# A change to a kernel

A Trainium2 kernel in Tile. Each change is traced through the code before it is run; then its result is given, and at the end why.

## The reference

~~~python
import numpy as np
def setup_inputs():
    batch, m, k, n = 16, 512, 512, 512
    return {
        "a": np.random.randn(batch, k, m).astype(np.float32),
        "b": np.random.randn(batch, n, k).astype(np.float32),
    }
def reference(a: np.ndarray, b: np.ndarray) -> np.ndarray:
    return np.matmul(a.transpose(0, 2, 1), b.transpose(0, 2, 1)).astype(np.float32)
import numpy as _np_drawn
_drawn = setup_inputs
def setup_inputs():
    _np_drawn.random.seed(27415084)
    return _drawn()
~~~

## The kernel

This version passes the check below.

~~~python
from contextlib import ExitStack
import concourse.bass as bass
import concourse.tile as tile
from concourse import bass_utils, mybir
from concourse.masks import make_identity
from concourse._compat import with_exitstack
@with_exitstack
def kernel_body(
    ctx: ExitStack,
    tc: tile.TileContext,
    a: bass.AP,
    b: bass.AP,
    out: bass.AP,
):
    nc = tc.nc
    P = 128
    B, K, M = a.shape
    _, N, _ = b.shape
    KO = K // P
    KJ = KO // 2
    MO = M // P
    NO = N // P
    assert B % 2 == 0
    f32 = mybir.dt.float32
    cdt = mybir.dt.bfloat16
    a_v = a.rearrange("b (ki ko) m -> b ki ko m", ko=KO)
    b_v = b.rearrange("b (ni no) k -> b ni no k", no=NO)
    out_v = out.rearrange("b (mi mo) n -> b mi mo n", mo=MO)
    LOADS = 4
    OUTS = 7
    LAG = 5
    with tc.tile_critical():
        sb = lambda name, shape, dt: ctx.enter_context(nc.sbuf_tensor(name, shape, dt))
        ps = lambda name, shape, dt: ctx.enter_context(nc.psum_tensor(name, shape, dt))
        sem = lambda name: ctx.enter_context(nc.semaphore(name))
        a_sb = [sb(f"a_sb{s}", [P, KO, M], f32) for s in range(LOADS)]
        b_sb = [sb(f"b_sb{s}", [P, NO, K], f32) for s in range(LOADS)]
        o_sb = [sb(f"o_sb{s}", [P, MO, N], f32) for s in range(OUTS)]
        a_bf = [sb(f"a_bf{s}", [P, KO, M], cdt) for s in range(2)]
        b_bf = [sb(f"b_bf{s}", [P, NO, K], cdt) for s in range(2)]
        bt_sb = [sb(f"bt_sb{s}", [P, KJ, N], f32) for s in range(2)]
        identity = sb("identity", [P, P], f32)
        bt_ps = [ps(f"bt_ps{s}", [P, KJ, NO, P], f32) for s in range(2)]
        o_ps = [ps(f"o_ps{s}", [P, N], f32) for s in range(MO)]
        a_in = [sem(f"a_in{s}") for s in range(LOADS)]
        b_in = [sem(f"b_in{s}") for s in range(LOADS)]
        o_out = [sem(f"o_out{s}") for s in range(OUTS)]
        turned = sem("turned")
        summed = sem("summed")
        id_go = sem("id_go")
        bc_go = sem("bc_go")
        bt_go = sem("bt_go")
        ac_go = sem("ac_go")
        oa_go = sem("oa_go")
        od_go = sem("od_go")
        def transposes(pe, x, y):
            w = b_bf[x][:].bitcast(f32).rearrange("p no (pk j) -> p no j pk", j=KJ)
            for j in range(KJ):
                for no in range(NO):
                    last = pe.transpose(bt_ps[y][:, j, no, :], w[:, no, j, :], identity[:])
            last.then_inc(turned, 1)
        def take(pe, s):
            pe.wait_ge(s, 1).then_inc(s, -1)
        def matmuls(pe, x, y, waits):
            a_r = a_bf[x][:].rearrange("p rk (pm rm) -> p rk rm pm", rm=MO)
            bt_h = bt_sb[y][:].bitcast(cdt).rearrange("p j (n h) -> p j h n", h=2)
            for rm in range(MO):
                waits(rm)
                for rk in range(KO):
                    last = pe.matmul(
                        o_ps[rm][:],
                        a_r[:, rk, rm, :],
                        bt_h[:, rk // 2, rk % 2, :],
                        start=(rk == 0),
                        stop=(rk == KO - 1),
                    )
                last.then_inc(summed, 1)
        with nc.Block() as block:
            @block.sync
            def _(sp):
                for i in range(B + LAG):
                    s, use = i % LOADS, i // LOADS
                    if i < B:
                        if use:
                            sp.wait_ge(turned, i - LOADS + 1)
                        sp.dma_start(b_sb[s][:], b_v[i]).then_inc(b_in[s], 16)
                        if use:
                            sp.wait_ge(summed, MO * (i - LOADS) + 1)
                        sp.dma_start(a_sb[s][:], a_v[i]).then_inc(a_in[s], 16)
                    j = i - LAG
                    if j >= 0:
                        if j + 1 < B:
                            sp.wait_ge(summed, MO * (j + 2))
                        else:
                            sp.wait_ge(oa_go, 4)
                            sp.wait_ge(od_go, 4)
                        sp.dma_start(out_v[j], o_sb[j % OUTS][:]).then_inc(o_out[j % OUTS], 16)
                for s in range(OUTS):
                    sp.wait_ge(o_out[s], 16 * len(range(s, B, OUTS)))
            @block.gpsimd
            def _(pool):
                pool.memset(identity[:], 0.0).then_inc(id_go, 1)
                pool.wait_ge(id_go, 1)
                pool.affine_select(
                    out=identity[:],
                    in_=identity[:],
                    compare_op=mybir.AluOpType.not_equal,
                    fill=1.0,
                    base=0,
                    pattern=[[-1, P]],
                    channel_multiplier=1,
                ).then_inc(id_go, 1)
            @block.vector
            def _(dve):
                def cast(i):
                    dve.wait_ge(b_in[i % LOADS], 16 * (i // LOADS + 1))
                    dve.tensor_copy(b_bf[i % 2][:], b_sb[i % LOADS][:]).then_inc(bc_go, 1)
                def turn(i):
                    dve.wait_ge(turned, i + 1)
                    dve.tensor_copy(
                        bt_sb[i % 2][:].rearrange("p j (ni no) -> p j ni no", no=NO),
                        bt_ps[i % 2][:].rearrange("p j no ni -> p j ni no"),
                    ).then_inc(bt_go, 1)
                cast(0)
                cast(1)
                turn(0)
                for i in range(B):
                    if i + 1 < B:
                        turn(i + 1)
                    if i >= OUTS:
                        dve.wait_ge(o_out[i % OUTS], 16 * (i // OUTS))
                    for rm in (0, 2):
                        dve.wait_ge(summed, MO * i + rm + 1)
                        dve.tensor_copy(o_sb[i % OUTS][:, rm, :], o_ps[rm][:]).then_inc(od_go, 1)
                        if rm == 0 and i + 2 < B:
                            cast(i + 2)
            @block.scalar
            def _(act):
                def cast(i):
                    act.wait_ge(a_in[i % LOADS], 16 * (i // LOADS + 1))
                    act.copy(a_bf[i % 2][:], a_sb[i % LOADS][:]).then_inc(ac_go, 1)
                cast(0)
                for i in range(B):
                    if i + 1 < B:
                        cast(i + 1)
                    if i >= OUTS:
                        act.wait_ge(o_out[i % OUTS], 16 * (i // OUTS))
                    for rm in (1, 3):
                        act.wait_ge(summed, MO * i + rm + 1)
                        act.copy(o_sb[i % OUTS][:, rm, :], o_ps[rm][:]).then_inc(oa_go, 1)
            @block.tensor
            def _(pe):
                def steady(rm):
                    take(pe, (od_go, oa_go)[rm % 2])
                def first(rm):
                    pass
                def last(rm):
                    pe.wait_ge((od_go, oa_go)[rm % 2], 1 + rm // 2)
                def multiply(x, y, waits):
                    take(pe, bt_go)
                    take(pe, ac_go)
                    matmuls(pe, x, y, waits)
                def turn(x):
                    take(pe, bc_go)
                    transposes(pe, x, x)
                pe.wait_ge(id_go, 2)
                turn(0)
                turn(1)
                multiply(0, 0, first)
                turn(0)
                multiply(1, 1, steady)
                with pe.Fori(0, (B - 4) // 2) as _i:
                    turn(1)
                    multiply(0, 0, steady)
                    turn(0)
                    multiply(1, 1, steady)
                multiply(0, 0, steady)
                turn(1)
                multiply(1, 1, last)
_INS = ['a', 'b']
_OUTS = [((16, 512, 512), 'float32')]
def kernel(**inputs):
    import numpy as _np
    import concourse.bacc as _bacc
    import concourse.tile as _tile
    from concourse import mybir as _mybir
    from concourse.bass_utils import run_bass_kernel_spmd as _run
    nc = _bacc.Bacc("TRN2", target_bir_lowering=False, num_devices=1)
    arrays, args = {}, []
    for name in _INS:
        a = _np.ascontiguousarray(inputs[name])
        if a.dtype.kind in "iu":
            a = a.astype(_np.int64)
        arrays[f"in_{name}_dram"] = a
        args.append(nc.dram_tensor(f"in_{name}_dram", a.shape, _mybir.dt.from_np(a.dtype), kind="ExternalInput").ap())
    for i, (shape, dtype) in enumerate(_OUTS):
        dt = _mybir.dt.from_np(_np.dtype(dtype))
        args.append(nc.dram_tensor(f"out_{i}_dram", shape, dt, kind="ExternalOutput").ap())
    with _tile.TileContext(nc) as tc:
        kernel_body(tc, *args)
    r = _run(nc, [arrays], core_ids=[0])
    got = tuple(r.results[0][f"out_{i}_dram"] for i in range(len(_OUTS)))
    return got[0]
~~~

## The check

Each version is built for the chip and then run in the instruction-level simulator with its race detector on. The run must end, and the outputs must be finite and agree with the reference within bounds. A version can fail by a data race, a semaphore race, a deadlock, NaN or inf, wrong values, a read of memory that it has not written, or a refusal by the build. The simulator fills memory that was never written with NaN and refuses most reads of bytes that still belong to an earlier tile. Tile gives a tile its slot at its first write; tiles of one tag take their slots in the order in which the code first writes them, while other ready work may be reordered; a deadlock over slots is found when the kernel is built. The race detector takes semaphore waits and drains, with what follows from them, as order. Queue order serves between TensorE's matmuls and transposes, except in the row-tile case below; on another engine it does not order a compute instruction's write after an earlier compute instruction's read, whatever the distance. It also counts as data races, when nothing orders them, two engines on one PSUM bank and 32-partition quadrant, reads included; two matmuls from different row tiles of one tiling mode into one bank and quadrant; and two Pool instructions in which different Q7 cores both read or both write the same 16 partitions, the cores being counted from each operand's start partition. A wait on an engine's compute instruction covers its earlier compute instructions. Most reads of SBUF or PSUM bytes last written under another tensor's name are refused, padding included.

## Change 1, to the kernel above

~~~diff
--- before.py
+++ after.py
@@ -89,11 +89,12 @@
                         sp.dma_start(a_sb[s][:], a_v[i]).then_inc(a_in[s], 16)
                     j = i - LAG
                     if j >= 0:
-                        if j + 1 < B:
+                        if j + 2 < B:
                             sp.wait_ge(summed, MO * (j + 2))
                         else:
-                            sp.wait_ge(oa_go, 4)
-                            sp.wait_ge(od_go, 4)
+                            sp.wait_ge(summed, MO * (B - 1))
+                            for s in (oa_go, od_go):
+                                sp.wait_ge(s, 2 * (j + 3 - B))
                         sp.dma_start(out_v[j], o_sb[j % OUTS][:]).then_inc(o_out[j % OUTS], 16)
                 for s in range(OUTS):
                     sp.wait_ge(o_out[s], 16 * len(range(s, B, OUTS)))
@@ -125,7 +126,7 @@
                 cast(1)
                 turn(0)
                 for i in range(B):
-                    if i + 1 < B:
+                    if i + 2 < B:
                         turn(i + 1)
                     if i >= OUTS:
                         dve.wait_ge(o_out[i % OUTS], 16 * (i // OUTS))
@@ -134,20 +135,29 @@
                         dve.tensor_copy(o_sb[i % OUTS][:, rm, :], o_ps[rm][:]).then_inc(od_go, 1)
                         if rm == 0 and i + 2 < B:
                             cast(i + 2)
+                    if i + 2 == B:
+                        turn(i + 1)
+                        s = (i + 1) % LOADS
+                        dve.wait_ge(a_in[s], 16 * ((i + 1) // LOADS + 1))
+                        dve.tensor_copy(
+                            a_bf[(i + 1) % 2][:, KO // 2:, :], a_sb[s][:, KO // 2:, :]
+                        ).then_inc(ac_go, 1)
             @block.scalar
             def _(act):
-                def cast(i):
+                def cast(i, part=slice(None)):
                     act.wait_ge(a_in[i % LOADS], 16 * (i // LOADS + 1))
-                    act.copy(a_bf[i % 2][:], a_sb[i % LOADS][:]).then_inc(ac_go, 1)
+                    act.copy(a_bf[i % 2][:, part, :], a_sb[i % LOADS][:, part, :]).then_inc(ac_go, 1)
                 cast(0)
                 for i in range(B):
-                    if i + 1 < B:
+                    if i + 2 < B:
                         cast(i + 1)
                     if i >= OUTS:
                         act.wait_ge(o_out[i % OUTS], 16 * (i // OUTS))
                     for rm in (1, 3):
                         act.wait_ge(summed, MO * i + rm + 1)
                         act.copy(o_sb[i % OUTS][:, rm, :], o_ps[rm][:]).then_inc(oa_go, 1)
+                    if i + 2 == B:
+                        cast(i + 1, slice(0, KO // 2))
             @block.tensor
             def _(pe):
                 def steady(rm):
@@ -156,9 +166,10 @@
                     pass
                 def last(rm):
                     pe.wait_ge((od_go, oa_go)[rm % 2], 1 + rm // 2)
-                def multiply(x, y, waits):
+                def multiply(x, y, waits, parts=1):
                     take(pe, bt_go)
-                    take(pe, ac_go)
+                    for _ in range(parts):
+                        take(pe, ac_go)
                     matmuls(pe, x, y, waits)
                 def turn(x):
                     take(pe, bc_go)
@@ -176,7 +187,7 @@
                     multiply(1, 1, steady)
                 multiply(0, 0, steady)
                 turn(1)
-                multiply(1, 1, last)
+                multiply(1, 1, last, parts=2)
 _INS = ['a', 'b']
 _OUTS = [((16, 512, 512), 'float32')]
 def kernel(**inputs):
~~~

### Trace

1. The hunks, in order. B=16, MO=4, LOADS=4, OUTS=7.
 - sync: the store branch now splits at `j + 2 < B`. Stores 14 and 15 wait on `summed` >= 60, then on `oa_go` and `od_go` >= `2 * (j + 3 - B)`.
 - vector, loop head: `turn(i + 1)` now runs there only for `i + 2 < B`.
 - vector, loop tail: at i=14 there is `turn(15)`, then a wait on `a_in[3]`, then a copy of ko 2..3 into `a_bf[1]` with `ac_go` +1.
 - scalar: `cast` gains `part`. Cast 15 moves behind the evacuations of batch 14 and covers ko 0..1, with `ac_go` +1.
 - tensor: `multiply` gains `parts`. The last one takes `ac_go` twice.

2. Do the loops still cover every batch? Vector `turn`: turn(0) comes before the loop, i=0..13 give turn(1)..turn(14), and the tail at i=14 gives turn(15). Scalar: cast(0), then i=0..13 give 1..14, and the tail gives 15. At i=15, `i + 2 == B` is 17 == 16, so nothing runs. The tensor queue does turns 0 and 1, multiply 0, turn 2, multiply 1, then six trips covering turns 3..14 and multiplies 2..13, then multiply 14, turn 15, multiply 15. The counts match.

3. Can the move cause a hang? Multiply 14 needs `bt_go` from turn(14) (vector i=13) and `ac_go` from cast(14) (scalar i=13). Neither was moved. Transposes 15 need `bc_go` from cast(15), issued on vector at i=13 after rm=0. Multiply 14's takes at rm 0..3 need the evacuations of batch 13. Vector at i=14 then waits for `summed` 57 and 59, and afterwards for `turned` 16, which the tensor queue reaches after multiply 14 with no further vector work. Scalar waits for 58 and 60. Multiply 15 then gets `bt_go` +1 and `ac_go` +2. No cycle shows.

4. Do the store waits still cover the data? For j=13, `summed` >= 60 means that multiply 14 has finished. Its `steady` takes consumed both increments of each evacuation semaphore for batch 13, so `o_sb[6]` is complete. For j=14, after `summed` >= 60 all decrements are past, because each take precedes the group that increments `summed`, and `last` only waits. From there `od_go` counts 2 for batch 14 and 4 for batch 15, and `oa_go` likewise. The value `2 * (14 + 3 - 16)` is 2 and for j=15 it is 4. Each semaphore has a single incrementing engine, so reaching 2 implies the right two copies. This is sound.

5. Is the write to `a_bf[1]` ordered after earlier reads? Its last readers are the matmuls of batch 13, which end at `summed` 56. Vector has waited for 59 and scalar for 60, so both writes follow them. The two halves are disjoint: ko 0..1 against 2..3. The source `a_sb[3]` is filled by load 15, and vector waits for `16 * (15 // 4 + 1)` = 64 on `a_in[3]`, which is four loads of 16. No later load rewrites that slot.

6. Are the operands legal, and do the transposes keep their banks apart? The new vector copy reads fp32 SBUF and writes bf16 SBUF at [128, 2, 512], an ordinary cast. `bt_ps[1]` is read by turn(15) after `turned` 16, and nothing writes it afterwards. `bt_sb[1]` was last read by multiply 13, long before. The evacuations read `o_ps` banks, and `last` waits `od_go`/`oa_go` >= 1 then 2 before the batch 15 groups overwrite banks 0..3. Batch 15's own increments come later on the same engine, so they cannot stand in for batch 14's.

7. Could an increment for batch 15 on `ac_go` satisfy the take of multiply 14? Vector's increment comes after `summed` 59 and scalar's after 60, while that take came before `summed` 57. So `ac_go` is 0 when the two new increments are issued, and neither leaks backwards.

8. What meets the two takes of multiply 15? `take` is `pe.wait_ge(s, 1).then_inc(s, -1)`, run twice on `ac_go`. The incrementers are `act.copy(...).then_inc(ac_go, 1)` and `dve.tensor_copy(...).then_inc(ac_go, 1)`. These are on different engines, which, as the Trainium skill's architecture page says, run in parallel and synchronise only through semaphores. Scalar waits for `summed` 60, its copy of rm=3 and `a_in[3]`. Vector waits for `turned` 16 and `a_in[3]`. No wait relates the two casts to each other. The first `wait_ge(ac_go, 1)` can therefore be met by scalar's increment or by vector's, and the other increment is unordered with that wait and with the decrement.

9. Does the pair of takes close this? By value, two decrements need two increments, so both halves are complete before the matmuls and the sums would be right. Yet the first wait taken alone has two possible setters: it does not say which half is ready, and the other increment may land before or after it. Through batch 14 `ac_go` had a single incrementing engine, whose own order fixed which copy met which take. Here no such order exists. `bt_go` does not supply one: vector's increment of it comes before the vector cast and says nothing of scalar's. This is exactly a wait that different increments can meet, and it is present on every schedule.

10. Weighing: hang, store counts, buffer reuse and operand rules all close. The remaining fault is the shared `ac_go` at the last multiply, with vector and scalar as unordered setters of a threshold of 1. The data would be complete, so wrong values are not expected. The race detector should report a semaphore race on `ac_go`. The doubt is whether it credits the pair of takes as a whole.

Verdict before the run: it fails with a semaphore race (chance of passing: 17 in 100).

### Result

The version failed with a semaphore race.

~~~text
SemaphoreRace: PE (I-585) waits for semaphore $120 ac_go >= 1, which can be met by Activation (I-408) (incremented it to 1) and also by DVE (I-301) (incremented it to 2): on hardware the wait may pass after either.
~~~

## Trying a fix

Steps 8 and 9 of the trace found it: the PE wait I-585 for `ac_go` >= 1 belongs to the last `multiply`; Activation I-408 raises `ac_go` to 1, DVE I-301 to 2, mutually unordered. Each half needs its own semaphore with one setter, so a wait names its cast.

~~~diff
--- before.py
+++ after.py
@@ -52,4 +52,5 @@
         bt_go = sem("bt_go")
         ac_go = sem("ac_go")
+        ad_go = sem("ad_go")
         oa_go = sem("oa_go")
         od_go = sem("od_go")
@@ -142,5 +143,5 @@
                         dve.tensor_copy(
                             a_bf[(i + 1) % 2][:, KO // 2:, :], a_sb[s][:, KO // 2:, :]
-                        ).then_inc(ac_go, 1)
+                        ).then_inc(ad_go, 1)
             @block.scalar
             def _(act):
@@ -167,8 +168,8 @@
                 def last(rm):
                     pe.wait_ge((od_go, oa_go)[rm % 2], 1 + rm // 2)
-                def multiply(x, y, waits, parts=1):
+                def multiply(x, y, waits, casts=(ac_go,)):
                     take(pe, bt_go)
-                    for _ in range(parts):
-                        take(pe, ac_go)
+                    for s in casts:
+                        take(pe, s)
                     matmuls(pe, x, y, waits)
                 def turn(x):
@@ -188,5 +189,5 @@
                 multiply(0, 0, steady)
                 turn(1)
-                multiply(1, 1, last, parts=2)
+                multiply(1, 1, last, casts=(ac_go, ad_go))
 _INS = ['a', 'b']
 _OUTS = [((16, 512, 512), 'float32')]
~~~

Only scalar now raises `ac_go`, sixteen times against sixteen takes, and only vector raises `ad_go`, once against one take. The last matmuls still follow both halves, and no wait moves, so no cycle is added. One more semaphore is needed. The remaining risk is a fault hidden by the first report, chiefly the new store waits of 2 on `oa_go` and `od_go`; `summed` >= 60 orders those after every decrement, so passing is likely. Chance of passing: 88 in 100.

The patched version passed the check.

The pass confirms that one setter per cast semaphore satisfies the check, and that the new store waits and moved casts hold with it; the patched version was not run on a chip. The patch removes the ambiguity that the check reports, adds no order between the casts and costs one semaphore. By the counts the two takes already held the matmuls until both casts were done, so the patch only quiets the check. "Each half needs its own semaphore" is too strong: by the counts, one wait for `ac_go` >= 2 would cover both increments.

## Why change 1 failed

The rule comes from the message and the check: a wait that either of two unordered increments can meet is a semaphore race. Before the change, scalar alone incremented `ac_go`, so its own order fixed which cast met which take.

By the code's arithmetic only the checker objects: two decrements need both increments, so the matmuls start after both halves are cast, whichever came first. Not run on a chip.

The trace in hindsight. The verdict before the run was right. Step 8 decided it by listing the setters of `ac_go`, and step 9 separated complete data from an ambiguous wait. The result settles the doubt in step 10: the checker judges each wait alone and gives no credit to the pair of takes. Step 9's view that the sums would be right stays not run for the failing version, since the check stopped at the race. The patched version's pass bears out the closing of hang, store counts, buffer reuse and operand rules in step 10, with the two casts on separate semaphores.

To carry over. When a change splits one producer's work over two engines, check whether both increment the same semaphore under a wait that either alone can satisfy, with neither increment ordered after the other or after that wait; waiting twice makes the count right but still leaves the first wait ambiguous to this checker.
